# A change to a kernel

A Trainium2 kernel in raw Bass. Each change is traced through the code before it is run; then its result is given, and at the end why.

## The inputs

From the reference program:

~~~python
D_MODEL = 1024
BATCH = 1
SEQ = 256
DEPTH = 1
CHUNK = 64
GMLP_BLOCK = 128
GMLP_GROUPS = 4
GMLP_WIDTH = D_MODEL
GMLP_GROUP_DIM = GMLP_WIDTH // GMLP_GROUPS
SB_HEADS = 16
SB_HEAD_DIM = 64
SB_WIDTH = SB_HEADS * SB_HEAD_DIM
SB_QBLOCK = 128
D_FF = 2816
N_BRANCHES = 2
D_IN = 2 * GMLP_WIDTH + 3 * SB_WIDTH + N_BRANCHES * D_MODEL
EPS = 1e-6
DEPTH_2 = 2
N_MIXERS = 4
HEAD_DIM = 128
GLA_HEADS = 4
GLA_DK = D_MODEL // 2 // GLA_HEADS
GLA_DV = D_MODEL // GLA_HEADS
GLA_GATE_RANK = 16
GLA_GATE_NORMALIZER = 16.0
GLA_COLS = (GLA_HEADS * GLA_DK, GLA_HEADS * GLA_DK, GLA_HEADS * GLA_DV, GLA_HEADS * GLA_DV, GLA_GATE_RANK)
MOBA_HEADS = D_MODEL // HEAD_DIM
MOBA_BLOCK = 256
MOBA_TOPK = 3
MOBA_QCHUNK = 16
MOBA_COLS = (D_MODEL, D_MODEL, D_MODEL)
ROPE_THETA = 500000.0
ROPE_DIM = HEAD_DIM // 4
NEG_INF = -1e30
GDN_HEADS = D_MODEL // HEAD_DIM
GDN_DK = HEAD_DIM
GDN_WIDTH = GDN_HEADS * GDN_DK
GDN_CONV = 4
HGRN_HEADS = 8
HGRN_F_DIM = 128
def setup_inputs(seed=0):
    out = dict(first_inputs(seed))
    for name, value in second_inputs(seed + 1).items():
        if name != "x":
            out[name + "_2"] = value
    return out
def setup_inputs(seed=0):
    import zlib
    import numpy as np
    out = dict(_drawn_inputs(seed))
    spreads = {}
    factors = {'b_gate': 5.086,
     'gmlp_ln_g': 4.105,
     'gmlp_ln_b': 3.698,
     'ff2_norm': 2.933,
     'gla_b_gk_2': 8.0,
     'gla_norm_g_2': 8.0}
    for name, (base, spread) in spreads.items():
        noise = np.random.default_rng([zlib.crc32(name.encode()), seed]).standard_normal(out[name].shape)
        drawn = base * np.exp(spread * noise) if base else spread * noise
        out[name] = __import__('jax').numpy.asarray(drawn.astype(out[name].dtype))
    for name, factor in factors.items():
        out[name] = (out[name] * factor).astype(out[name].dtype)
    return out
~~~

## The kernel

This version passes the check below. Parts that the changes do not touch are left out, as marked.

~~~python
from contextlib import ExitStack
import numpy as np
import concourse.bass as bass
from concourse import mybir
F32 = mybir.dt.float32
FR = mybir.dt.float32r
I32 = mybir.dt.int32
ALU = mybir.AluOpType
ACT = mybir.ActivationFunctionType
AX = mybir.AxisListType.X
P = 128
D = 1024
FF = 2816
NR = 5
NS = 6
# ... lines 16 to 20 left out
FIRST_EPS = 1e-6
LN_EPS = 1e-5
# ... lines 23 to 35 left out
def build(nc, x, ff1_norm, ff1_w_gate, ff1_w_up, ff1_w_down, mix_norm, w_in, b_gate, gmlp_ln_g, gmlp_ln_b,
# ... lines 37 to 40 left out
    with ctx:
        sems = {}
        def S(name):
            if name not in sems:
                sems[name] = ctx.enter_context(nc.semaphore("s_" + name))
            return sems[name]
        def sb(name, shape, dt=F32, where=ctx):
            return where.enter_context(nc.sbuf_tensor(name, shape, dt))
        st = sb("st", [P, 96])
        raw = sb("raw", [P, NR, 1024])
        wh = sb("wh", [P, NS, 1024], FR)
        wl = sb("wl", [P, NS, 1024], FR)
        X = sb("X", [P, 2, D])
        XTH = sb("XTH", [P, 8, 256], FR)
        XTL = sb("XTL", [P, 8, 256], FR)
        gbc = sb("gbc", [P, D])
        bbc = sb("bbc", [P, D])
        SC = sb("SC", [P, 4, 512])
        ident = sb("ident", [P, P])
# ... lines 60 to 67 left out
        ps = ctx.enter_context(nc.psum_tensor("ps", [P, 8, 512], F32))
        SQ = ps[:, 6, :]
        ss = st[:, 0:4]
        rs = st[:, 8:10]
        bn = st[:, 16:40].rearrange("p (t h s) -> p t h s", t=2, h=2)
        mv = st[:, 40:44].rearrange("p (t s) -> p t s", t=2)
        pos_i = st[:, 48:50].bitcast(I32)
# ... lines 75 to 80 stand in the diff
            ffn_tiles["f1"] = (sb("HHf1", [P, 22, 256], FR, phase), sb("HLf1", [P, 22, 256], FR, phase),
                               sb("SGf1", [P, 2, 512], F32, phase), sb("HBf1", [P, 4, 512], F32, phase))
        with ExitStack() as phase:
            Q, K, V, U, VG = [sb(n, [P, 2, D], F32, phase) for n in ("Q", "K", "V", "U", "VG")]
            YAH, YAL, YBH, YBL = [sb(n, [P, 8, 256], FR, phase) for n in ("YAH", "YAL", "YBH", "YBL")]
# ... lines 86 to 89 left out
            SP_ = SC[:, 0:2, :].rearrange("p a n -> p (a n)")[:, 0:768]
# ... lines 91 to 213 left out
        for half in range(2):
# ... lines 215 to 223 left out
        for half in range(2):
# ... lines 225 to 229 left out
        for key in (("la", 0), ("la", 1), "dec"):
# ... lines 231 to 257 left out
        def filled(key):
            return S("filled"), aux_table[key][1]
        def emptied(key):
            sem, count = aux_table[key][3]
            return S(sem), count
        def high(key):
            return S(f"hi{aux_table[key][0]}"), aux_table[key][4]
        def aux4(key):
            return ps[:, aux_bank(key), :].rearrange("p (k n) -> p k n", k=4)
        def rows(t):
            return slice(t * P, (t + 1) * P)
        def cols(half):
            return slice(512 * half, 512 * half + 512)
        def hsl(half):
            return slice(4 * half, 4 * half + 4)
        SCALED = (1, 2, 3)
        def load_chunk(e, j):
            src, n, width, k0 = chunks[j]
            if j >= NR:
                e.wait_ge(S("wl"), j - NR + 1)
# ... lines 278 to 292 stand in the diff
        def pe_last_fill(key, ins):
            pe_seen["fills"] += 1
            assert aux_table[key][1] == pe_seen["fills"], key
            ins.then_inc(S("filled"), 1)
        def pe_wait_free(e, key):
            for sem, count in filter(None, aux_table[key][2]):
                e.wait_ge(S(sem), count)
        def pe_turn(e, key, srcs):
            pe_wait_free(e, key)
            for i, src in enumerate(srcs):
                ins = e.transpose(ps[:, aux_bank(key), i * P:(i + 1) * P], src, ident[:, :])
# ... lines 304 to 311 stand in the diff
        def wait_parts(key_of):
            def wait(e, part, t, kt):
                if kt % 4 == 0:
                    if part == "h":
                        e.wait_ge(*high(key_of(t, kt // 4)))
                    else:
                        e.wait_ge(*emptied(key_of(t, kt // 4)))
# ... lines 319 to 321 left out
        def pe_products(e, name, t, j, lh, ll, wait):
            b, at, end, width, kts = blocks[name]
            s, (_, n, _, k0) = j % NS, chunks[j]
# ... lines 325 to 329 left out
            for c in range(n):
# ... lines 331 to 334 left out
                if t == 0 and c == 0:
                    e.wait_ge(S("wl"), j + 1)
# ... lines 337 to 359 left out
                yield None
        def pe_plain(e, name, lh, ll, wait=None, tail=0, side=()):
            for now in pe_gemm(e, name, lh, ll, wait, tail):
                if now is None:
# ... lines 364 to 369 stand in the diff
        def pe_last(e, name, lh, ll, stage, wait=None, tail=4):
            b, at, end, width, kts = blocks[name]
            for now in pe_gemm(e, name, lh, ll, wait, tail):
                if now == (1, end - at - 1) and stage in FIRST:
                    for t, h in FIRST[stage]:
                        pe_turn_x(e, stage, t, h)
                yield now
        def pe_ffn(e, f, stage, halves):
            HH, HL, SG, HB = ffn_tiles[f]
            def turn_h(cb, n):
                for t in range(2):
                    e.wait_ge(*ev(f"{f}u{512 * cb}", t))
                    pe_turn(e, ("h", f, cb, t), [HB[:, (2 * cb + t) % 4, rows(k)] for k in range(n // P)])
# ... lines 383 to 393 left out
            for now in pe_gemm(e, f"{f}d0", HH, HL, wait_h):
# ... lines 395 to 400 left out
        def pe_mixer(e):
            done = set()
            e.wait_ge(S("const"), CONSTS)
            def run(name, lh=XTH, ll=XTL, wait=None, tail=0, side=()):
# ... lines 405 to 410 left out
            def mix(half):
                for t in range(2):
                    key = ("mix", t, half)
                    pe_wait_free(e, key)
                    e.wait_ge(*emptied("ws"))
# ... lines 416 to 421 left out
            def turn_ya(half):
                for t in range(2):
                    e.wait_ge(*emptied(("mix", t, half)))
# ... lines 425 to 436 left out
            def attention():
# ... lines 438 to 460 left out
                def scores(k):
                    key, m = ("z", k), k % 2
                    pe_wait_free(e, key)
                    e.wait_ge(*emptied(("qk", k)))
# ... lines 465 to 520 left out
            for now in pe_gemm(e, "wb0", YBH, YBL, wait_yb):
# ... lines 522 to 531 left out
            for now in pe_gemm(e, "wo0", YAH, YAL, wait_parts(lambda t, half: ("m", t, half)), 4):
# ... lines 533 to 538 left out
        def pe_gla(e):
# ... lines 540 to 545 left out
            e.wait_ge(S("wl"), at + 1)
# ... lines 547 to 557 left out
            def gates():
# ... lines 559 to 591 left out
                def head_scores(h):
                    key = ("st", h)
                    pe_wait_free(e, key)
                    if h == 0:
                        for t in range(2):
                            e.wait_ge(*emptied(("qdt", t)))
                            e.wait_ge(*emptied(("kit", t)))
# ... lines 599 to 618 left out
                def head_out(h):
# ... lines 620 to 623 left out
                    e.wait_ge(*emptied(("kv", h)))
# ... lines 625 to 651 left out
            for now in pe_gemm(e, "go0", GTH, GTL, wait_parts(lambda t, half: ("o", t, half)), 4):
# ... lines 653 to 656 left out
        def pe_moba(e):
            done, pt, ot = set(), set(), set()
            def heads():
# ... lines 660 to 665 left out
                for i in range(8 + 1):
                    if i < 8:
                        m, key = i % 2, ("mz", i)
                        pe_wait_free(e, key)
                        e.wait_ge(*emptied(("mqk", i)))
# ... lines 671 to 687 left out
            def values():
                for h0 in range(0, 8, 2):
# ... lines 690 to 692 left out
                    if h0 % 4 == 0:
                        for t in range(2):
                            e.wait_ge(*ev(f"mv{h0 // 4}", t))
                    if h0 >= 4:
                        e.wait_ge(S("vl"), h0 // 2 - 1)
                    for h in range(h0, h0 + 2):
                        e.wait_ge(*emptied(("mpt", h)))
# ... lines 700 to 711 left out
            pe_plain(e, "mk0", XTH, XTL)
            done.add("mk0")
            side.append(heads())
            for name in ("mq1", "mk1", "mv0", "mv1"):
                pe_plain(e, name, XTH, XTL, side=side)
# ... lines 717 to 719 left out
            for now in pe_gemm(e, "mo0", OTH, OTL, wait_ot):
                if now is None:
                    advance(side)
                else:
                    while not {2 * now[1], 2 * now[1] + 1} <= ot:
                        advance(side)
            for now in pe_last(e, "mo1", OTH, OTL, 7):
                if now is None:
                    advance(side)
# ... lines 729 to 737 stand in the diff
            pe_gla(e)
            pe_ffn(e, "f3", 5, LAST[5])
            pe_moba(e)
            pe_ffn(e, "f4", 7, LAST[7])
        def act_program(e):
            at_chunk = {"next": 0, "step": 0, "own": 0, "rows": 0, "squares": None}
            def own(ins):
                at_chunk["own"] += 1
                ins.then_inc(S("act"), 1)
                return at_chunk["own"]
            def high_to(last):
                while at_chunk["next"] <= min(last, len(chunks) - 1):
                    j = at_chunk["next"]
                    m = chunks[j][1] * chunks[j][2]
                    if j >= NS:
                        e.wait_ge(S("used"), j - NS + 1)
                    e.wait_ge(S(f"raw{j % NR}"), 16 * (j // NR + 1))
                    e.activation(wh[:, j % NS, 0:m], raw[:, j % NR, 0:m], ACT.Copy).then_inc(S("wh"), 1)
                    at_chunk["next"] += 1
            def more():
                high_to(at_chunk["step"] + LEAD)
            def block(name, tail=0):
# ... lines 760 to 768 left out
                if tail:
                    high_to(end - tail - 1 + LEAD)
                    yield 0
                    for j in range(end - tail, end - 2):
                        high_to(j + LEAD)
# ... lines 774 to 777 left out
                for t in block(name, tail):
                    if t is None:
                        advance(side)
            def split(key, dst, src):
                e.wait_ge(*filled(key))
# ... lines 783 to 788 stand in the diff
                if at_chunk["squares"] is not None:
                    e.wait_ge(*at_chunk["squares"])
                at_chunk["rows"] += half
                ins = e.activation(SQ, X[:, t, cols(half)], ACT.Square, accum_out=ss[:, 2 * t + half:2 * t + half + 1])
                if half == 0:
                    at_chunk["squares"] = (S("act"), own(ins))
                else:
                    ins.then_inc(S("sq"), 1)
                    at_chunk["squares"] = (S("sq"), at_chunk["rows"])
            def tables(name):
                e.preload_act_table_set(name)
            def first_x(stage):
                for r, h in FIRST.get(stage, ()):
                    split_x(stage, r, h)
            def ffn(f, stage, halves, rs_stage, side):
                HH, HL, SG, HB = ffn_tiles[f]
                left = list(halves)
                def split_h(cb, n):
                    for t in range(2):
                        key = ("h", f, cb, t)
                        m = n // P
                        split(key, HH[:, 4 * cb:4 * cb + m, rows(t)], aux4(key)[:, 0:m, :])
                before = None
                for cb, (c0, n) in enumerate(CBS):
                    name = f"{f}g{c0}"
                    steps = 0
                    for t in block(name, 4 if cb == 0 else 0):
# ... lines 816 to 820 left out
                            continue
                        if cb == 0 and t == 0:
                            while left:
                                split_x(stage, *left.pop(0))
# ... lines 825 to 831 stand in the diff
                        if rs_stage:
                            e.wait_ge(S(f"rs{t}"), rs_stage)
                        e.activation(SG[:, t, 0:n], ps[:, bank_of(name, t), 0:n], ACT.Silu,
                                     scale=rs[:, t:t + 1] if rs_stage else 1.0).then_inc(ev(name, t)[0], 1)
# ... lines 836 to 845 left out
                for t in block(f"{f}d1", 5):
                    if t is None:
                        if steps == 0 and f in ("f1", "f2"):
# ... lines 849 to 859 left out
            def rotary():
                ang, a2, a1, a0, al, acc, pr, rd = [a[:, :, :] for a in rot]
                e.wait_ge(S("turns"), 1)
                e.activation(a1, pr, ACT.Sin, scale=6.2831854820251465).then_inc(S("sin"), 1)
                e.wait_ge(S("turns"), 2)
                e.activation(a0, a2, ACT.Sin, scale=6.2831854820251465).then_inc(S("cos"), 1)
# ... lines 866 to 869 left out
            def mixer():
                done = set()
                def plain(name, dst, half, side):
                    for t in block(name):
                        if t is None:
                            advance(side)
                        elif t == 0:
                            e.wait_ge(*product(name, t))
                            e.activation(dst[:, t, cols(half)], ps[:, bank_of(name, t), :], ACT.Copy,
                                         scale=rs[:, t:t + 1]).then_inc(ev(name, t)[0], 1)
                    done.add(name)
                def gelu(name, dst, half, t):
                    e.wait_ge(*product(name, t))
                    e.activation(dst[:, t, cols(half)], ps[:, bank_of(name, t), :], ACT.Gelu,
                                 scale=rs[:, t:t + 1]).then_inc(ev(name, t)[0], 1)
                tables("gelu_and_others")
                for half in range(2):
                    for t in block(f"vg{half}", 4 if half == 0 else 0):
                        if t is None:
                            continue
# ... lines 890 to 896 stand in the diff
                def split_ya(half):
                    for t in range(2):
                        key = ("ya", t, half)
                        split(key, YAH[:, hsl(half), rows(t)], aux4(key))
                for t in block("u0"):
                    if t is not None:
                        if t == 0:
                            e.wait_ge(*emptied("ws"))
# ... lines 905 to 914 left out
                for t in block("q0"):
# ... lines 916 to 919 left out
                    elif t == 0:
                        e.wait_ge(*product("q0", 0))
                        e.activation(Q[:, 0, cols(0)], ps[:, bank_of("q0", 0), :], ACT.Copy,
                                     scale=rs[:, 0:1]).then_inc(ev("q0", 0)[0], 1)
# ... lines 924 to 926 left out
                def attention():
                    def copy_pair(k):
                        if k >= 2:
                            e.wait_ge(*filled(("z", k - 2)))
                        e.wait_ge(*filled(("qk", k)))
                        e.activation(QK[:, k % 2, :], ps[:, aux_bank(("qk", k)), :], ACT.Copy).then_inc(
# ... lines 933 to 935 left out
                    for k in range(8 + 1):
# ... lines 937 to 953 left out
                        if k < 8:
                            if k > 0:
                                e.wait_ge(S("spl"), k)
                            e.wait_ge(*emptied(("z", k)))
# ... lines 958 to 969 left out
                        if k < 8:
# ... lines 971 to 973 left out
                            e.activation(SPH[:, :], SP_, ACT.Copy).then_inc(S("sph"), 1)
                        more()
                        yield
                        if k > 0:
                            e.wait_ge(S("y"), k)
                            e.activation(YBH[:, k - 1, :], ps[:, 7, 0:256], ACT.Copy).then_inc(S("yh"), 1)
# ... lines 980 to 1018 left out
            def gla():
                done = set()
                def copy_first(name, dst, at):
                    e.wait_ge(*product(name, 0))
                    e.activation(dst[:, 0, at], ps[:, bank_of(name, 0), :], ACT.Copy).then_inc(ev(name, 0)[0], 1)
# ... lines 1024 to 1034 left out
                def gates():
                    yield
                    for t in range(2):
                        e.wait_ge(*emptied(("la", t)))
# ... lines 1039 to 1045 left out
                    e.wait_ge(*filled("dec"))
                    e.activation(DEC[:, :, :, :].rearrange("p t h c -> p (t h c)"), ps[:, aux_bank("dec"), 0:16],
                                 ACT.Exp).then_inc(emptied("dec")[0], 1)
# ... lines 1049 to 1051 left out
                    for t in range(2):
# ... lines 1053 to 1057 left out
                        e.wait_ge(*filled(("cum", t)))
                        e.activation(E1[:, 0, :], ps[:, b, :], ACT.Exp).then_inc(S("ecum"), 1)
                        e.activation(E1[:, 1, :], ps[:, b, :], ACT.Exp, scale=-1.0).then_inc(
                            emptied(("cum", t))[0], 1)
                        e.wait_ge(*filled(("suf", t)))
                        e.activation(KE[:, t, :], ps[:, b2, :], ACT.Exp).then_inc(emptied(("suf", t))[0], 1)
                        yield
                        for tag, dst in (("qdt", QDT), ("kit", KIT)):
                            e.wait_ge(*filled((tag, t)))
                            e.activation(dst[:, :, rows(t)], aux4((tag, t)), ACT.Copy).then_inc(
                                emptied((tag, t))[0], 1)
                        yield
                    def head_scores(h):
# ... lines 1071 to 1073 left out
                        e.wait_ge(*filled(("kv", h)))
                        e.activation(SS[:, m, 0, :], ps[:, aux_bank(("kv", h)), 0:256], ACT.Copy).then_inc(
# ... lines 1076 to 1107 left out
                for half in range(2):
                    name = f"gg{half}"
                    for t in block(name):
                        if t is None:
                            advance(side)
                        else:
                            e.wait_ge(*product(name, t))
                            e.activation(GG[:, t, cols(half)], ps[:, bank_of(name, t), :], ACT.Silu).then_inc(
# ... lines 1116 to 1125 left out
            def moba():
                done, pt, ot = set(), set(), set()
                parts = (slice(0, P), slice(P, 384))
                def copy_first(name, dst, half):
                    e.wait_ge(*product(name, 0))
                    e.activation(dst[:, 0, cols(half)], ps[:, bank_of(name, 0), :], ACT.Copy).then_inc(
                        ev(name, 0)[0], 1)
                def heads():
                    def copy_head(i):
                        if i >= 2:
                            e.wait_ge(*filled(("mz", i - 2)))
                        e.wait_ge(*filled(("mqk", i)))
                        e.activation(QKT[:, i % 2, :], ps[:, aux_bank(("mqk", i)), :], ACT.Copy).then_inc(
# ... lines 1139 to 1141 left out
                    for i in range(8 + 1):
# ... lines 1143 to 1148 left out
                        if i > 0:
                            key = ("mpt", i - 1)
                            e.wait_ge(*filled(key))
                            e.activation(PT[:, i - 1, :], ps[:, aux_bank(key), 0:384], ACT.Copy).then_inc(
# ... lines 1153 to 1163 left out
                def values():
                    for h0 in range(0, 8, 2):
# ... lines 1166 to 1168 left out
                        e.activation(OTH[:, h0:h0 + 2, :].rearrange("p a n -> p (a n)"), ps[:, 6 + h0 // 2 % 2, :],
                                     ACT.Copy).then_inc(S("vh"), 1)
# ... lines 1171 to 1193 left out
                for j in range(at, end):
                    high_to(j - 1 + LEAD)
                    at_chunk["step"] = j
                    for _ in range(2):
                        while not {2 * (j - at), 2 * (j - at) + 1} <= ot:
                            advance(side)
                    advance(side)
                for t in block("mo1", 4):
                    if t is None:
                        advance(side)
                    elif t == 1:
# ... lines 1205 to 1215 stand in the diff
            tables("silu_and_others")
            ffn("f2", 3, LAST[3], 3, ())
            gla()
            tables("silu_and_others")
            ffn("f3", 5, LAST[5], 0, ())
# ... lines 1221 to 1223 left out
        def dve_program(e):
            at_chunk = {"next": 0, "step": 0, "own": 0}
            def own(ins):
                at_chunk["own"] += 1
                ins.then_inc(S("dv"), 1)
            def wait_own():
                e.wait_ge(S("dv"), at_chunk["own"])
            def low_to(last):
                while at_chunk["next"] <= min(last, len(chunks) - 1):
                    j = at_chunk["next"]
                    m = chunks[j][1] * chunks[j][2]
                    e.wait_ge(S("wh"), j + 1)
                    e.tensor_tensor(wl[:, j % NS, 0:m], raw[:, j % NR, 0:m], wh[:, j % NS, 0:m].bitcast(F32),
                                    ALU.subtract).then_inc(S("wl"), 1)
                    at_chunk["next"] += 1
            def more():
                low_to(at_chunk["step"] + LEAD)
            def block(name, tail=0):
# ... lines 1242 to 1250 left out
                if tail:
                    low_to(end - tail - 1 + LEAD)
                    yield 0
                    for j in range(end - tail, end - 2):
                        low_to(j + LEAD)
# ... lines 1256 to 1262 left out
            def product_of(name, t):
                e.wait_ge(*product(name, t))
                return ps[:, bank_of(name, t), 0:blocks[name][3]]
            def low(key, dst, src, top):
                e.wait_ge(*high(key))
# ... lines 1268 to 1273 stand in the diff
                    low_x(stage, r, h)
            def scaled_x(t, half):
                e.tensor_tensor(SC[:, 2 * t + half, :], X[:, t, cols(half)], gbc[:, cols(half)], ALU.mult).then_inc(
                    S(f"xg{t}{half}"), 1)
            def rms_tail(name, t, half, load):
                e.wait_ge(*ev(name, t))
# ... lines 1280 to 1285 stand in the diff
                    e.scalar_tensor_tensor(X[:, t, cols(half)], X[:, t, cols(half)], rs[:, t:t + 1], gbc[:, cols(half)],
                                           ALU.mult, ALU.mult).then_inc(S(f"xg{t}{half}"), 1)
            def layer_norm(name, t, half, stage):
                e.wait_ge(*ev(name, t))
                own(e.bn_stats(bn[:, t, half, :], X[:, t, cols(half)]))
# ... lines 1291 to 1298 stand in the diff
                                               ALU.subtract, ALU.mult))
                e.wait_ge(S(f"rs{t}"), stage)
                e.wait_ge(S("bbc"), 16 * (stage - 2))
                wait_own()
                for h in range(2):
                    e.scalar_tensor_tensor(X[:, t, cols(h)], X[:, t, cols(h)], rs[:, t:t + 1], bbc[:, cols(h)],
                                           ALU.mult, ALU.add).then_inc(S(f"xg{t}{h}"), 1)
            def residual(name, t, half, stage):
                o = product_of(name, t)
                e.scalar_tensor_tensor(X[:, t, cols(half)], X[:, t, cols(half)], ALPHA, o, ALU.mult, ALU.add).then_inc(
                    ev(name, t)[0], 1)
                layer_norm(name, t, half, stage)
            def ffn(f, stage, halves, side):
# ... lines 1312 to 1319 left out
                for cb, (c0, n) in enumerate(CBS):
                    steps = 0
                    for t in block(f"{f}g{c0}", 4 if cb == 0 else 0):
# ... lines 1323 to 1327 left out
                        while cb == 0 and t == 0 and left:
                            low_x(stage, *left.pop(0))
                    name = f"{f}u{c0}"
                    for t in block(name):
# ... lines 1332 to 1336 left out
                        if stage in SCALED:
                            ins = e.scalar_tensor_tensor(dst, o, rs[:, t:t + 1], SG[:, t, 0:n], ALU.mult, ALU.mult)
                        else:
                            ins = e.tensor_tensor(dst, o, SG[:, t, 0:n], ALU.mult)
                        ins.then_inc(ev(name, t)[0], 1)
                    before = (cb, n)
                def down(half, t):
                    name = f"{f}d{half}"
                    if f in ("f3", "f4"):
# ... lines 1346 to 1351 stand in the diff
                        rms_tail(name, t, half, 1)
                    elif half == 1:
                        full_rms(t)
                steps = 0
# ... lines 1356 to 1364 left out
                for t in block(f"{f}d1", 5):
                    if t is None:
                        if steps == 0 and f == "f1":
# ... lines 1368 to 1374 left out
            def rotary():
# ... lines 1376 to 1408 left out
                e.tensor_tensor(pr, acc, rd, ALU.subtract).then_inc(S("turns"), 1)
# ... lines 1410 to 1414 left out
                e.tensor_tensor(a2, acc, rd, ALU.subtract).then_inc(S("turns"), 1)
# ... lines 1416 to 1421 left out
            def mixer():
                done = set()
                def second(name, dst, half):
                    o = product_of(name, 1)
                    e.tensor_scalar(dst[:, 1, cols(half)], o, rs[:, 1:2], None, ALU.mult).then_inc(ev(name, 1)[0], 1)
# ... lines 1427 to 1433 left out
                def group_norms(half, t):
# ... lines 1435 to 1440 left out
                    for i, c in groups:
                        e.bn_aggr(LNB[:, i, 6:8], LNB[:, i, 0:6]).then_inc(S("lna"), 1)
                    e.wait_ge(S("lna"), 2 * (2 * half + t) + 2)
                    e.wait_ge(S("gbc"), 16 * 2)
# ... lines 1445 to 1450 left out
                    for i, c in groups:
                        ins = e.scalar_tensor_tensor(VG[:, t, c], VG[:, t, c], LNB[:, i, 0:1], bbc[:, c],
# ... lines 1453 to 1465 left out
                e.wait_ge(*filled("ws"))
                e.tensor_copy(WT[:, :, :], aux4("ws")).then_inc(emptied("ws")[0], 1)
                def mixed(half):
                    for t in range(2):
                        key = ("mix", t, half)
                        e.wait_ge(*filled(key))
# ... lines 1472 to 1474 left out
                        for g in range(2):
                            gg = 2 * half + g
                            c = slice(256 * gg, 256 * gg + 256)
                            ins = e.scalar_tensor_tensor(U[:, t, c], ps[:, aux_bank(key), 256 * g:256 * g + 256],
                                                         bs[:, gg:gg + 1], U[:, t, c], ALU.add, ALU.mult)
                        ins.then_inc(emptied(key)[0], 1)
# ... lines 1481 to 1498 left out
                def attention():
                    yield
                    for k in range(8 + 1):
# ... lines 1502 to 1506 left out
                        if k > 0:
# ... lines 1508 to 1512 left out
                            e.tensor_tensor(z[:, :, 256:384], z[:, :, 256:384], second, ALU.subtract).then_inc(
                                S("cumz"), 1)
                        if k < 8:
# ... lines 1516 to 1518 left out
                            e.wait_ge(*filled(key))
                            e.scalar_tensor_tensor(Z[:, k % 2, :].rearrange("p (a n) -> p a n", a=2), ps[:, 4:6, 0:384],
                                                   0.125, neg[:, :].unsqueeze(1).broadcast_to([P, 2, 384]),
                                                   ALU.mult, ALU.add).then_inc(emptied(key)[0], 1)
# ... lines 1523 to 1532 left out
                        if k < 8:
                            e.wait_ge(S("sph"), k + 1)
                            e.tensor_tensor(SPL[:, :], SP_, SPH[:, :].bitcast(F32), ALU.subtract).then_inc(S("spl"), 1)
                        more()
                        yield
                        if k > 0:
                            e.wait_ge(S("yh"), k)
                            e.tensor_tensor(YBL[:, k - 1, :], ps[:, 7, 0:256], YBH[:, k - 1, :].bitcast(F32),
                                            ALU.subtract).then_inc(S("yl"), 1)
# ... lines 1542 to 1546 left out
                def gate(name, dst, half, bias, t):
                    o = product_of(name, t)
                    e.scalar_tensor_tensor(dst[:, t, cols(half)], o, rs[:, t:t + 1], bias[:, cols(half)],
                                           ALU.mult, ALU.add).then_inc(ev(name, t)[0], 1)
# ... lines 1551 to 1617 left out
            def gla():
# ... lines 1619 to 1635 left out
                def gates():
# ... lines 1637 to 1653 left out
                    for t in range(2):
                        e.wait_ge(S("ecum"), t + 1)
                        e.wait_ge(*ev("gq", t))
                        e.scalar_tensor_tensor(QG[:, t, :], QG[:, t, :], 128.0 ** -0.5, E1[:, 0, :],
                                               ALU.mult, ALU.mult).then_inc(S("qd"), 1)
                        e.wait_ge(*emptied(("suf", t)))
                        e.wait_ge(*ev("gk", t))
                        e.tensor_tensor(KE[:, t, :], KG[:, t, :], KE[:, t, :], ALU.mult).then_inc(S("ke"), 1)
                        e.wait_ge(S("ke"), t + 1)
                        e.tensor_tensor(KG[:, t, :], KG[:, t, :], E1[:, 1, :], ALU.mult).then_inc(S("ki"), 1)
                        yield
                        yield
                    def head_scores(h):
# ... lines 1667 to 1670 left out
                        e.wait_ge(*filled(key))
                        e.tensor_scalar(STm[:, m, :, :].rearrange("p a b -> p (a b)"), ps[:, aux_bank(key), 0:P],
                                        BIG, -BIG, ALU.min, ALU.max).then_inc(emptied(key)[0], 1)
                        e.wait_ge(*emptied(key))
                        for t in range(2):
                            for r in (0, 64):
                                ins = e.tensor_tensor(STm[r:r + 64, m, t, :], STm[r:r + 64, m, t, :],
# ... lines 1678 to 1680 left out
                        e.wait_ge(*filled(key))
                        e.wait_ge(S("state0"), h + 1)
                        e.wait_ge(*emptied("dec"))
                        e.scalar_tensor_tensor(SS[:, m, 1, :], SS[:, m, 0, :], DEC[:, 0, h, 1:2], ps[:, 6, 0:256],
                                               ALU.mult, ALU.add).then_inc(S("kv6"), 1)
                        e.wait_ge(S("kv6"), h + 1)
                        e.scalar_tensor_tensor(SS[:, m, 2, :], SS[:, m, 1, :], DEC[:, 1, h, 0:1],
                                               ps[:, aux_bank(key), 256:512], ALU.mult, ALU.add).then_inc(
                            emptied(key)[0], 1)
                    def head_out(h):
                        vs = slice(256 * h, 256 * h + 256)
                        if h == 0:
                            e.wait_ge(S("gbc"), 16 * 6)
                        for t in range(2):
                            i = 4 * t + h
                            e.wait_ge(S("orr"), 2 * h + t + 1)
                            e.scalar_tensor_tensor(O[:, t, vs], ps[:, 7, 256 * t:256 * t + 256], OS[:, i, 1:2],
                                                   gbc[:, vs], ALU.mult, ALU.mult).then_inc(S("og"), 1)
                    def half_out(half):
                        e.wait_ge(S("og"), 4 * half + 4)
                        for t in range(2):
                            e.wait_ge(*ev(f"gg{half}", t))
                            e.tensor_tensor(O[:, t, cols(half)], O[:, t, cols(half)], GG[:, t, cols(half)],
                                            ALU.mult).then_inc(S("oo"), 1)
# ... lines 1705 to 1740 left out
            def moba():
# ... lines 1742 to 1744 left out
                def copy_second(name, dst, half):
                    o = product_of(name, 1)
                    e.tensor_copy(dst[:, 1, cols(half)], o).then_inc(ev(name, 1)[0], 1)
                def rope(name, dst, half, count):
                    v = dst[:, :, cols(half)].rearrange("p t (h d) -> p t h d", h=4)
                    x1, x2 = v[:, :, :, 0:16], v[:, :, :, 16:32]
# ... lines 1751 to 1761 left out
                    for t in range(2):
                        e.tensor_tensor(x1[:, t], r0[:, t], r1[:, t], ALU.subtract)
                        ins = e.tensor_tensor(x2[:, t], r2[:, t], r3[:, t], ALU.add)
                    ins.then_inc(S("rope"), 1)
                def heads():
                    scale = 128.0 ** -0.5
                    yield
                    for i in range(8 + 1):
                        m = i % 2
                        if i < 8:
                            key = ("mz", i)
                            e.wait_ge(*filled(key))
                            if i >= 2:
                                e.wait_ge(*filled(("mpt", i - 2)))
                            e.scalar_tensor_tensor(PR[:, m, :], ps[:, aux_bank(key), 0:384], scale, neg2[:, :],
                                                   ALU.mult, ALU.add).then_inc(emptied(key)[0], 1)
                            e.wait_ge(*emptied(key))
# ... lines 1779 to 1781 left out
                            e.tensor_scalar(mx[:, i, 2:4], mx[:, i, 0:2], -1.0, None, ALU.mult).then_inc(S("mx"), 1)
# ... lines 1783 to 1799 left out
                def values():
                    for h0 in range(0, 8, 2):
# ... lines 1802 to 1805 left out
                        e.tensor_tensor(OTL[:, h0:h0 + 2, :].rearrange("p a n -> p (a n)"), ps[:, 6 + h0 // 2 % 2, :],
                                        top.bitcast(F32), ALU.subtract).then_inc(S("vl"), 1)
# ... lines 1808 to 1836 left out
                for j in range(at, end):
                    low_to(j - 1 + LEAD)
# ... lines 1839 to 1845 left out
                for t in block("mo1", 4):
                    if t is None:
                        advance(side)
                    else:
                        if t == 1:
                            first_x(7)
# ... lines 1852 to 1868 stand in the diff
            ffn("f2", 3, LAST[3], ())
            gla()
            ffn("f3", 5, LAST[5], ())
            moba()
            ffn("f4", 7, LAST[7], ())
        def pool_program(e):
            count = {"const": 0, "own": 0}
# ... lines 1876 to 1884 left out
            def own(ins):
                count["own"] += 1
                ins.then_inc(S("pl"), 1)
                e.wait_ge(S("pl"), count["own"])
            def load_g(src):
                e.dma_start(gbc[:, :], src).then_inc(S("gbc"), 16)
            def load_b(src):
                e.dma_start(bbc[:, :], src).then_inc(S("bbc"), 16)
            def recip_sqrt(dst, src, scale, eps, n):
                own(e.tensor_scalar(dst, src, scale, eps, ALU.mult, ALU.add))
                return e.tensor_tensor(dst, dst, mhalf[:, 0:n], ALU.pow)
            def rms(stage):
                for t in range(2):
                    e.wait_ge(S("sq"), 2 * (stage - 1) + t + 1)
                    own(e.tensor_tensor(rs[:, t:t + 1], ss[:, 2 * t:2 * t + 1], ss[:, 2 * t + 1:2 * t + 2], ALU.add))
                    recip_sqrt(rs[:, t:t + 1], rs[:, t:t + 1], 1.0 / D, FIRST_EPS, 1).then_inc(S(f"rs{t}"), 1)
                    e.wait_ge(S(f"rs{t}"), stage)
# ... lines 1902 to 1908 stand in the diff
            fill(mhalf[:, :], -0.5)
            e.dma_start(pos_i, positions.rearrange("o (t p) -> p (o t)", p=P),
                        allow_slow_non_contiguous=True).then_inc(S("pos"), 16)
            fill(ones[:, :], 1.0)
# ... lines 1913 to 1923 left out
            fill(sufL[:, :], 1.0)
            keep(sufL[:, :], ALU.is_ge, -1, 1, -1, P, 0.0)
            fill(sufL[64:128, 0:64], 0.0)
            fill(chones[:, :], 0.0)
# ... lines 1928 to 1941 stand in the diff
            wraw = U[:, 0, 0:512].rearrange("p (g s) -> p g s", g=4)
            e.dma_start(wraw, gmlp_w_s[0].rearrange("g t s -> t g s")).then_inc(S("wraw"), 16)
            e.dma_start(bs[:, :], gmlp_b_s[0].rearrange("g t -> t g"), allow_slow_non_contiguous=True).then_inc(
                S("bs"), 16)
# ... lines 1946 to 1948 left out
            for half in range(2):
                for t in range(2):
                    i0 = 4 * t + 2 * half
                    e.wait_ge(S("lna"), 2 * (2 * half + t) + 2)
                    recip_sqrt(LNB[:, i0:i0 + 2, 0], LNB[:, i0:i0 + 2, 7], 1.0, FIRST_EPS, 2).then_inc(S("lnr"), 1)
                    e.wait_ge(S("lnr"), 2 * half + t + 1)
            e.wait_ge(S("vgn"), 4)
            load_g(b_gate[0, 0:D].partition_broadcast(P))
            load_b(b_gate[0, D:2 * D].partition_broadcast(P))
# ... lines 1958 to 1967 stand in the diff
            e.dma_start(wgk[:, :], gla_w_gk[0]).then_inc(S("wgk"), 16)
            e.dma_start(bgk[:, :], gla_b_gk[0].partition_broadcast(P)).then_inc(S("bgk"), 16)
            for h in range(4):
                for t in range(2):
                    i = 4 * t + h
                    e.wait_ge(S("osq"), 2 * h + 2)
                    recip_sqrt(OS[:, i, 1:2], OS[:, i, 0:1], 1.0 / 256, FIRST_EPS, 1).then_inc(S("orr"), 1)
                    e.wait_ge(S("orr"), 2 * h + t + 1)
            e.wait_ge(S("og"), 8)
            load_g(ln_g[0, 0].partition_broadcast(P))
# ... lines 1978 to 1984 stand in the diff
        blk = ctx.enter_context(nc.Block())
        blk.sync(lambda e: sp_program(e))
        blk.tensor(lambda e: pe_program(e))
        blk.scalar(lambda e: act_program(e))
        blk.vector(lambda e: dve_program(e))
        blk.gpsimd(lambda e: pool_program(e))
_INS = ["x", "ff1_norm", "ff1_w_gate", "ff1_w_up", "ff1_w_down", "mix_norm", "w_in", "b_gate", "gmlp_ln_g",
        "gmlp_ln_b", "gmlp_w_s", "gmlp_b_s", "w_branch_a", "w_branch_b", "w_out", "ff2_norm", "ff2_w_gate",
        "ff2_w_up", "ff2_w_down", "final_norm", "positions_2", "gla_w_in_2", "gla_w_gk_2", "gla_b_gk_2",
# ... lines 1994 to 2010 left out
~~~

## The check

Each version is built for the chip and then run in the instruction-level simulator with its race detector on. The run must end, and the outputs must be finite and agree with the reference within bounds. A version can fail by a data race, a semaphore race, a deadlock, NaN or inf, wrong values, a read of memory that it has not written, or a refusal by the build. The simulator fills memory that was never written with NaN and refuses most reads of bytes that still belong to an earlier tile.

## Change 1, to the kernel above

~~~diff
--- before.py
+++ after.py
@@ -75,6 +75,7 @@
         posf = st[:, 52:54]
         mhalf = st[:, 56:64]
         chones = st[:, 64:66]
+        gcol = st[:, 72:80]
         ffn_tiles = {}
         with ExitStack() as phase:
             rot = [sb(f"rot{i}", [P, 2, 16], F32, phase) for i in range(8)]
@@ -278,15 +279,16 @@
             e.dma_start(raw[:, j % NR, 0:n * width].rearrange("p (k n) -> p k n", k=n), src).then_inc(
                 S(f"raw{j % NR}"), 16)
         def sp_program(e):
-            e.dma_start(X[:, 0, :], x[0, 0:P, :]).then_inc(S("x0"), 16)
+            e.dma_start(X[:, 0, cols(0)], x[0, 0:P, cols(0)]).then_inc(S("x00"), 16)
             load_chunk(e, 0)
+            e.dma_start(X[:, 0, cols(1)], x[0, 0:P, cols(1)]).then_inc(S("x01"), 16)
             load_chunk(e, 1)
             e.dma_start(X[:, 1, :], x[0, P:2 * P, :]).then_inc(S("x1"), 16)
             for j in range(2, len(chunks)):
                 load_chunk(e, j)
             for t in range(2):
                 for h in range(2):
-                    e.wait_ge(S(f"xg{t}{h}"), 8)
+                    e.wait_ge(S(f"xg{t}{h}"), 7)
                     e.dma_start(out[0, rows(t), cols(h)], X[:, t, cols(h)]).then_inc(S("stored"), 16)
             e.wait_ge(S("stored"), 64)
         pe_seen = {"fills": 0}
@@ -304,8 +306,11 @@
             pe_last_fill(key, ins)
         def pe_turn_x(e, stage, t, half):
             key = ("x", stage, t, half)
-            e.wait_ge(S(f"xg{t}{half}"), stage)
-            if stage in SCALED:
+            if stage == 1:
+                e.wait_ge(S("x1" if t else f"x0{half}"), 16)
+            else:
+                e.wait_ge(S(f"xg{t}{half}"), stage - 1)
+            if stage in SCALED[1:]:
                 pe_turn(e, key, [SC[:, 2 * t + half, rows(i)] for i in range(4)])
             else:
                 pe_turn(e, key, [X[:, t, half * 512 + i * P:half * 512 + (i + 1) * P] for i in range(4)])
@@ -364,6 +369,8 @@
                     advance(side)
         def pe_first(e, name, stage, halves):
             for now in pe_gemm(e, name, XTH, XTL, wait_x(stage), 4):
+                if now == (0, 1) and stage == 1:
+                    pe_turn_x(e, 1, 0, 1)
                 if now == (0, 3):
                     for t, h in halves:
                         pe_turn_x(e, stage, t, h)
@@ -729,9 +736,15 @@
             while side:
                 advance(side)
         def pe_program(e):
+            def idle(n):
+                for _ in range(n):
+                    e.matmul(ps[:, 6, 0:P], ident[:, :], ident[:, :], start=True, stop=True)
             e.wait_ge(S("const"), 2)
-            for h in range(2):
-                pe_turn_x(e, 1, 0, h)
+            idle(3)
+            e.wait_ge(S("grow"), 16)
+            e.transpose(ps[:, 7, 0:8], SC[0:8, 0, 0:P], ident[0:8, 0:8]).then_inc(S("gturn"), 1)
+            pe_turn_x(e, 1, 0, 0)
+            idle(3)
             pe_ffn(e, "f1", 1, [(1, 0), (1, 1)])
             pe_mixer(e)
             pe_ffn(e, "f2", 3, LAST[3])
@@ -783,6 +796,13 @@
                 e.activation(dst, src, ACT.Copy).then_inc(high(key)[0], 1)
             def split_x(stage, t, half):
                 key = ("x", stage, t, half)
+                if stage == 1:
+                    e.wait_ge(*filled(key))
+                    for i in range(4):
+                        k = 4 * half + i
+                        ins = e.activation(XTH[:, k, rows(t)], aux4(key)[:, i, :], ACT.Copy, scale=gcol[:, k:k + 1])
+                    ins.then_inc(high(key)[0], 1)
+                    return
                 split(key, XTH[:, hsl(half), rows(t)], aux4(key))
             def squares(t, half, *updated):
                 e.wait_ge(*updated)
@@ -825,7 +845,7 @@
                             if f == "f1":
                                 for r in range(2):
                                     for h in range(2):
-                                        squares(r, h, S(f"x{r}"), 16)
+                                        squares(r, h, S("x1" if r else f"x0{h}"), 16)
                         e.wait_ge(*product(name, t))
                         if cb > 0:
                             e.wait_ge(*ev(f"{f}u{CBS[cb - 1][0]}", t))
@@ -890,7 +910,7 @@
                         if half == 0 and t == 0:
                             for r, h in LAST[2]:
                                 split_x(2, r, h)
-                            e.wait_ge(S("xg11"), 2)
+                            e.wait_ge(S("xg11"), 1)
                         if half == 0:
                             e.wait_ge(S(f"rs{t}"), 2)
                         gelu(f"vg{half}", VG, half, t)
@@ -1205,11 +1225,14 @@
                         first_x(7)
                 while side:
                     advance(side)
-            e.dma_start(gbc[:, :], ff1_norm[0].partition_broadcast(P)).then_inc(S("gbc_first"), 16)
+            e.dma_start(SC[0:8, 0, 0:P], ff1_norm[0].rearrange("(k p) -> k p", p=P)).then_inc(S("grow"), 16)
             tables("silu_and_others")
-            high_to(0)
-            for h in range(2):
-                split_x(1, 0, h)
+            e.wait_ge(S("gturn"), 1)
+            e.activation(gcol, ps[:, 7, 0:8], ACT.Copy).then_inc(S("gcol"), 1)
+            e.wait_ge(S("gcol"), 1)
+            split_x(1, 0, 0)
+            high_to(1)
+            split_x(1, 0, 1)
             high_to(3)
             ffn("f1", 1, [(1, 0), (1, 1)], 1, [rotary_steps()])
             mixer()
@@ -1268,6 +1291,14 @@
                 e.tensor_tensor(dst, src, top.bitcast(F32), ALU.subtract).then_inc(emptied(key)[0], 1)
             def low_x(stage, t, half):
                 key = ("x", stage, t, half)
+                if stage == 1:
+                    e.wait_ge(*high(key))
+                    for i in range(4):
+                        k = 4 * half + i
+                        ins = e.scalar_tensor_tensor(XTL[:, k, rows(t)], aux4(key)[:, i, :], gcol[:, k:k + 1],
+                                                     XTH[:, k, rows(t)].bitcast(F32), ALU.mult, ALU.subtract)
+                    ins.then_inc(emptied(key)[0], 1)
+                    return
                 low(key, XTL[:, hsl(half), rows(t)], aux4(key), XTH[:, hsl(half), rows(t)])
             def first_x(stage):
                 for r, h in FIRST.get(stage, ()):
@@ -1280,6 +1311,11 @@
                 e.wait_ge(S("gbc"), 16 * load)
                 scaled_x(t, half)
             def full_rms(t):
+                e.wait_ge(S("sq"), 6 + t + 1)
+                own(e.tensor_scalar(rs[:, t:t + 1], ss[:, 2 * t:2 * t + 1], ss[:, 2 * t + 1:2 * t + 2], 1.0 / D,
+                                    ALU.add, ALU.mult))
+                wait_own()
+                e.tensor_scalar(rs[:, t:t + 1], rs[:, t:t + 1], FIRST_EPS, None, ALU.add).then_inc(S("mean_square"), 1)
                 e.wait_ge(S("gbc"), 16 * 5)
                 e.wait_ge(S(f"rs{t}"), 4)
                 for half in range(2):
@@ -1291,8 +1327,9 @@
                 if half == 0:
                     return
                 wait_own()
-                e.bn_aggr(mv[:, t, :], st[:, 16 + 12 * t:28 + 12 * t]).then_inc(S("agg"), 1)
-                e.wait_ge(S("agg"), 2 * (stage - 5) + t + 1)
+                own(e.bn_aggr(mv[:, t, :], st[:, 16 + 12 * t:28 + 12 * t]))
+                wait_own()
+                e.tensor_scalar(rs[:, t:t + 1], mv[:, t, 1:2], LN_EPS, None, ALU.add).then_inc(S("agg"), 1)
                 e.wait_ge(S("gbc"), 16 * (stage + 2))
                 for h in range(2):
                     own(e.scalar_tensor_tensor(X[:, t, cols(h)], X[:, t, cols(h)], mv[:, t, 0:1], gbc[:, cols(h)],
@@ -1346,6 +1383,9 @@
                         residual(name, t, half, 6 if f == "f3" else 8)
                         return
                     o = product_of(name, t)
+                    if f == "f1" and half == 0:
+                        for sem in (("x00", "x01") if t == 0 else ("x1",)):
+                            e.wait_ge(S(sem), 16)
                     e.scalar_tensor_tensor(X[:, t, cols(half)], o, 0.5, X[:, t, cols(half)], ALU.mult, ALU.add).then_inc(
                         ev(name, t)[0], 1)
                     if f == "f1":
@@ -1852,17 +1892,9 @@
                         residual("mo1", t, 1, 7)
                 while side:
                     advance(side)
-            e.wait_ge(S("x0"), 16)
-            e.wait_ge(S("gbc_first"), 16)
-            for h in range(2):
-                scaled_x(0, h)
-            low_to(0)
-            for h in range(2):
-                low_x(1, 0, h)
+            low_x(1, 0, 0)
             low_to(1)
-            e.wait_ge(S("x1"), 16)
-            for h in range(2):
-                scaled_x(1, h)
+            low_x(1, 0, 1)
             low_to(3)
             ffn("f1", 1, [(1, 0), (1, 1)], [rotary()])
             mixer()
@@ -1902,7 +1934,7 @@
             def layer_norm(stage):
                 for t in range(2):
                     e.wait_ge(S("agg"), 2 * (stage - 5) + t + 1)
-                    recip_sqrt(rs[:, t:t + 1], mv[:, t, 1:2], 1.0, LN_EPS, 1).then_inc(S(f"rs{t}"), 1)
+                    e.tensor_tensor(rs[:, t:t + 1], rs[:, t:t + 1], mhalf[:, 0:1], ALU.pow).then_inc(S(f"rs{t}"), 1)
                     e.wait_ge(S(f"rs{t}"), stage)
             fill(ident[:, :], 0.0)
             keep(ident[:, :], ALU.not_equal, 0, 1, -1, P, 1.0)
@@ -1928,14 +1960,12 @@
             fill(chones[0:64, 0:1], 1.0)
             fill(chones[64:128, 1:2], 1.0)
             assert count["const"] == CONSTS
-            for t in range(2):
-                for h in range(2):
-                    e.wait_ge(S(f"xg{t}{h}"), 1)
+            e.wait_ge(S("wl"), 5)
             load_g(mix_norm[0].partition_broadcast(P))
             rms(1)
             for t in range(2):
                 for h in range(2):
-                    e.wait_ge(S(f"xg{t}{h}"), 2)
+                    e.wait_ge(S(f"xg{t}{h}"), 1)
             rms(2)
             load_g(gmlp_ln_g[0].rearrange("g c -> (g c)").partition_broadcast(P))
             load_b(gmlp_ln_b[0].rearrange("g c -> (g c)").partition_broadcast(P))
@@ -1958,10 +1988,13 @@
             e.wait_ge(*ev("gb1", 1))
             load_g(ff2_norm[0].partition_broadcast(P))
             rms(3)
+            e.wait_ge(S("xg11"), 2)
+            load_g(final_norm.partition_broadcast(P))
+            for t in range(2):
+                e.wait_ge(S("mean_square"), t + 1)
+                e.tensor_tensor(rs[:, t:t + 1], rs[:, t:t + 1], mhalf[:, 0:1], ALU.pow).then_inc(S(f"rs{t}"), 1)
+                e.wait_ge(S(f"rs{t}"), 4)
             e.wait_ge(S("xg11"), 3)
-            load_g(final_norm.partition_broadcast(P))
-            rms(4)
-            e.wait_ge(S("xg11"), 4)
             e.dma_start(gbc[:, :].rearrange("p (a b) -> p a b", a=4),
                         gla_norm_g[0].partition_broadcast(P).unsqueeze(1).broadcast_to([P, 4, 256])).then_inc(
                 S("gbc"), 16)
@@ -1978,7 +2011,7 @@
             load_b(ln_b[0, 0].partition_broadcast(P))
             layer_norm(5)
             for stage, (i, k) in ((6, (0, 1)), (7, (1, 0)), (8, (1, 1))):
-                e.wait_ge(S("xg11"), stage - 1)
+                e.wait_ge(S("xg11"), stage - 2)
                 load_g(ln_g[i, k].partition_broadcast(P))
                 load_b(ln_b[i, k].partition_broadcast(P))
                 layer_norm(stage)
~~~

### Trace

1. Hunks in order.
- `gcol = st[:, 72:80]`: eight new columns of `st` [P, 96].
- SP: X row 0 arrives in halves on `x00` and `x01`; the final `xg` wait drops 8 to 7.
- `pe_turn_x`: stage 1 transposes X on load semaphores; other stages wait `stage - 1`; SC serves stages 2 and 3.
- `pe_first`: turn (0,1) at `(0, 1)`.
- `pe_program`: idle matmuls into bank 6, an 8-column transpose into bank 7.
- ACT `split_x`: four scaled copies at stage 1; the squares' waits and the `xg11` wait are renamed; the prologue loads the norm into SC.
- DVE: `low_x`, `full_rms`, `layer_norm`, waits in `down`, prologue.
- Pool: pow only in `layer_norm`, `wl` 5, `xg` shifts, a stage 4 built on `mean_square`.

2. `gcol` bytes. Printed slices of `st` end at `chones` 64:66, and 72:80 lies inside 96. Lines 60 to 67 are left out; no printed line claims 72:80. DMA writes `SC[0:8, 0, 0:P]`, `grow` reaches 16, and PE waits 16. The transpose takes [8,128] with `ident[0:8, 0:8]` and gives [128,8] in bank 7. ACT waits `gturn` 1, copies to `gcol`, and waits `gcol` 1. Thus gcol[p,k] = norm[128k+p], which matches `XTH[:, k, rows(t)]`. Only the written part of SC is read, and `ident` is ready at `const` 2.

3. Could banks 6 or 7 collide? Idle writes go to `ps[:, 6, 0:P]`; `SQ` is bank 6, written by ACT. ACT's first square follows `split_x(1,1,1)`, whose `filled` increment comes from a PE transpose after both idles. The Trainium skill's TensorE page states that matmuls complete in program order, so the idles are done. For bank 7, ACT reads columns 0:8 after `gturn`; the next printed writer of bank 7 is attention, far later. `aux_bank` is left out, so the banks of the x keys cannot be confirmed. Squares in bank 6 coexist with x turns, and z spans 4:6; that fits auxiliary banks 4 and 5 but does not prove it.

4. Prologue, by hand. PE: turn (0,0) after `x00` 16, `filled` 1, three idles, then chunk 0. ACT: `split_x(1,0,0)`, then `high_to(1)` gives `wh` 2, then waits for the second fill. DVE: `low_x(1,0,0)`, then `low_to(1)` gives `wl` 2. PE needs `wl` 1 and 2 for chunks 0 and 1 and the first half's high and low parts; all exist before the second fill. At width 512 a raw slot of 1024 holds two k-tiles, so chunks 0 and 1 cover k-tiles 0 to 3. At `(0, 1)` PE turns half 1; chunk 2 begins at k-tile 4, where it is first needed. ACT and DVE then serve it and proceed to chunk 3. The fill order stays (0,0), (0,1), (1,0), (1,1), as the assertion in `pe_last_fill` requires. No cycle appears.

5. Does Pool's `e.wait_ge(S("wl"), 5)` hang? `rs0` for the first Silu needs Pool's `rms(1)`, hence chunk 4 lowered before ACT and DVE wait on it. `high_to(3)` and `low_to(3)` give only 4. The tail block then runs `high_to(end - tail - 1 + LEAD)`, here `high_to(LEAD - 1)`, before `yield 0`. `LEAD` is left out. However `block(f"{f}d1", 5)` needs all five tail chunks converted before the first product, so end-6+LEAD ≥ end-1, giving LEAD ≥ 5. Chunk 4 is therefore converted first: SP loads it without a wait since 4 < NR, and slot 4 < NS needs no `used`. `wl` reaches 5.

6. Stage-1 operands. ACT reads PSUM with a per-partition scale, the form already used with `rs`. DVE's `scalar_tensor_tensor` has one PSUM tensor, a pointer scalar and one SBUF tensor, so the one-PSUM-input limit holds. DVE waits `high(key)`, incremented on the fourth ACT copy. The PSUM page calls ScalarE strict FIFO; `gcol` and all four slices precede that increment. The value is x·g minus its high part, as before.

7. Removed block in DVE: the waits on `x0`, `gbc_first` and `x1` go with it. DVE first touches X in `down`, which now waits `x00` and `x01` for t=0 and `x1` for t=1 at half 0. Readers of X before that write are PE, ordered by the product wait, and ACT's squares, which precede ACT's SG writes in ACT order. SC's first DVE write comes after f1 products, hence after the norm transpose.

8. `xg` counts without stage 1: stage 2 gives 1, 3 gives 2, 4 gives 3, 5 to 8 give 4 to 7. Store waits 7; turns wait stage-1; Pool waits 1, then 2 before `final_norm`, 3 before the gla norm, and `stage - 2` = 4, 5, 6. All agree. `gbc` loads still number mix 1, ln 2, gate 3, ff2 4, final 5, gla 6, ln_g 7, matching `16 * load`, `16 * 5` and `16 * (stage + 2)`. An `xg` wait in an unprinted line cannot be checked.

9. `full_rms`. DVE waits `sq` 7 or 8, which follows every ACT read of the old `rs`. It forms (ss0+ss1)/D, waits its own count, adds EPS and increments `mean_square`. Pool raises to -0.5, and `rs{t}` becomes 4. The half-0 squares are covered: each square waits for the former one. Pool needs only `xg11` 2 first, long past, so t=0 completes before DVE goes to t=1.

10. `layer_norm`. `own(bn_aggr)` then `wait_own` orders `mv` for the addition and for the later subtract. The sum goes to `rs`; is an older reader of `rs` pending? Stage-4 and later readers are DVE's own scale steps, whose `xg` increments PE waits for ahead of the later products that DVE waits for, and Pool's previous write was awaited through `rs{t}`. `agg` still rises twice a stage, 1 and 2 at stage 5, 7 and 8 at stage 8, with Pool waiting 2*(stage-5)+t+1. DVE waits `rs{t}` before reading the power.

11. Weighing. No printed line yields a fault; semaphore shifts are consistent and the early-chunk order is live. The riskiest new access is ACT's read of bank 7 beside the first x turn, kept in order by `gturn` provided x keys use other banks, which stays unprinted. The forecast is a pass.

Verdict before the run: it passes the check (chance of passing: 83 in 100).

### Result

The version passed the check.

## Why change 1 passed

A near version deadlocked:

~~~text
DeadlockException: Deadlock detected!
simulate(): machine quiescent with 46 timeline(s) still parked — deadlock:
  core 0 I-10610: parked on SemWait { wait: SyncWait { sync_type: semaphore, id: 125, ant_name: Some("s_ev0"), wait_mode: sem_ge_imm, wait_value: Some(8), wait_reg: None }, receive_overhead_ns: 7 }
  core 0 I-12376: parked on SemWait { wait: SyncWait { sync_type: semaphore, id: 179, ant_name: Some("s_lna"), wait_mode: sem_ge_imm, wait_value: Some(2), wait_reg: None }, receive_overhead_ns: 35 }
[cut]
~~~

From that version to this one:

~~~diff
--- before.py
+++ after.py
@@ -911,5 +911,5 @@
                             for r, h in LAST[2]:
                                 split_x(2, r, h)
-                            e.wait_ge(S("xg11"), 2)
+                            e.wait_ge(S("xg11"), 1)
                         if half == 0:
                             e.wait_ge(S(f"rs{t}"), 2)
~~~

With the prologue's `scaled_x` calls removed, stage 1 no longer increments `xg11`. Its first increment comes from the stage-2 scaling after f1 and its second from stage 3, which is reached only through the mixer's own products. Every wait on the old numbering must therefore drop by one.

The easiest to miss is ACT's wait inside the first `vg0` block. It is now `e.wait_ge(S("xg11"), 1)`, met by stage 2.

The near version kept 2 there. ACT would then wait, before any `gelu`, for stage 3 of a mixer that needs ACT to go on: a cycle. Without `gelu` there is no VG, so DVE's `bn_aggr` cannot bring `lna` to 2. The message shows `s_lna` parked at 2, which is likely Pool's first `e.wait_ge(S("lna"), 2 * (2 * half + t) + 2)`. It also shows `s_ev0` parked at 8, whose owner is not printed. The message is cut and does not show the `xg11` wait itself. The one differing line and the counts tie it.

The deciding rule comes from the code: a `wait_ge` threshold must be reachable from increments that do not depend on the waiter getting past that wait. The other shifted waits (PE `stage - 1`, Pool 1, 2, 3 and `stage - 2`, store 7) fit the same counts.

On a chip. No chip run of this version is shown, and a pass in the simulator leaves that open.

The trace in hindsight. Step 8 decided it, by recounting `xg`: stage 2 gives 1, stage 3 gives 2, stages 5 to 8 give 4 to 7. Those numbers hold. Its list covers store, turns and Pool but leaves out ACT's wait in `vg0`, the one on which the near version deadlocked.

Step 1 is false in "the `xg11` wait are renamed": the name stays and the threshold falls from 2 to 1. Step 3 calls attention the next printed writer of bank 7; the printed lines there only read `ps[:, 7, 0:256]`, and the write is left out.

Steps 3, 4 and 5 rested on left-out lines: `aux_bank`, the chunk widths, and `LEAD` with `block`. The pass settles, for the simulator only, the bank 7 doubt, the unprinted `st` columns and Pool's `wl` 5 wait. It does not confirm an exact value of `LEAD`.

To carry over. When a change removes one increment from a counted semaphore, list every wait on that name on every engine and check each new threshold against the increments available before the waiter itself must proceed.
